# A change to a kernel

A Trainium2 kernel in raw Bass. Each change is traced through the code before it is run; then its result is given, and at the end why.

## The inputs

From the reference program:

~~~python
D_MODEL = 1024
BATCH = 1
SEQ = 256
DEPTH = 2
DEC_BATCH = 8
DEC_SEQ = 4
PAST_LEN = 2048
PAGE_SIZE = 128
GLA_HEADS = 4
GLA_DK = D_MODEL // 2
GLA_DV = D_MODEL
GLA_HDK = GLA_DK // GLA_HEADS
GLA_HDV = GLA_DV // GLA_HEADS
GLA_GATE_RANK = 16
GLA_TAU = 16.0
GLA_CHUNK = 64
GLA_SPLITS = [GLA_DK, 2 * GLA_DK, 2 * GLA_DK + GLA_DV, 2 * GLA_DK + 2 * GLA_DV]
GLA_IN = 2 * GLA_DK + 2 * GLA_DV + GLA_GATE_RANK
D_RNN = 1280
RG_BLOCKS = 8
RG_BLOCK = D_RNN // RG_BLOCKS
CONV_W = 4
RG_C = 8.0
PEER_HEADS = 8
PEER_NKEYS = 128
PEER_N = PEER_NKEYS * PEER_NKEYS
PEER_DQ = 256
PEER_DHALF = PEER_DQ // 2
PEER_TOPK = 16
PEER_TOKEN_BLOCK = 256
EPS = 1e-6
N_GLA = (DEPTH + 1) // 2
N_RG = DEPTH // 2
kernel_name = 'hybrid_gla_rglru_peer_step'
~~~

The reference program's inputs, by name, type and shape:

~~~text
x_prompt: float32 [1, 256, 1024]
x_sample: float32 [8, 4, 1024]
c_prompt: float32 [1, 1024]
c_sample: float32 [8, 1024]
state_gla: float32 [1, 8, 4, 128, 256]
state_rglru_h: float32 [1, 8, 1280]
state_rglru_conv: float32 [1, 8, 3, 1280]
ada_w: float32 [2, 1024, 6144]
ada_b: float32 [2, 6144]
norm_mix_g: float32 [2, 1024]
norm_ffn_g: float32 [2, 1024]
gla_w_in: float32 [1, 1024, 3088]
gla_w_gate2: float32 [1, 16, 512]
gla_b_gate: float32 [1, 512]
gla_onorm_g: float32 [1, 256]
gla_w_out: float32 [1, 1024, 1024]
rg_w_in: float32 [1, 1024, 2560]
rg_conv_w: float32 [1, 4, 1280]
rg_conv_b: float32 [1, 1280]
rg_w_a: float32 [1, 8, 160, 160]
rg_b_a: float32 [1, 1280]
rg_w_x: float32 [1, 8, 160, 160]
rg_b_x: float32 [1, 1280]
rg_lambda: float32 [1, 1280]
rg_w_out: float32 [1, 1280, 1024]
peer_w_q: float32 [2, 1024, 2048]
peer_sub_keys: float32 [2, 8, 2, 128, 128]
peer_u: float32 [2, 16384, 1024]
peer_v: float32 [2, 16384, 1024]
final_norm_g: float32 [1024]
~~~

## The kernel

This version passes the check below. Parts that the changes do not touch are left out, as marked.

~~~python
from contextlib import ExitStack
import concourse.bass as bass
from concourse import mybir
F32 = mybir.dt.float32
F32R = mybir.dt.float32r
U32 = mybir.dt.uint32
BF16 = mybir.dt.bfloat16
ALU = mybir.AluOpType
ACT = mybir.ActivationFunctionType
AX_X = mybir.AxisListType.X
P = 128
D = 1024
KD = D // P
SEQ = 256
NB, NT = 8, 4
# ... lines 16 to 18 left out
HEADS, HDV = 4, 256
CH = 64
NCH = SEQ // CH
# ... lines 22 to 25 left out
PH, TOPK, NKEY = 8, 16, 128
SLOTS = PH * TOPK
TOKS = 4
LATE = SEQ // TOKS
EARLY = NKEY - LATE
POOL_LOWS = 48
POOL_ALL = POOL_LOWS + LATE
# ... lines 33 to 38 stand in the diff
    at = {}
    for n in range(PICKS):
        at.setdefault(first + n * step // 4, []).append(n)
# ... lines 42 to 56 left out
for _name, _n in (("ident", 128), ("iota", 128), ("keep", T), ("causal", CH), ("sample_causal", 32), ("seq_mask", NB)):
# ... lines 58 to 118 left out
def build_step(nc, xt, ct, par, con, ada, gla_in, w_lr, w_gate2, gla_out, wq, keys, u_tab, u_rows, v_tab, rg_in, gates,
               rg_out, rg_tail, gla_state, h_state, conv_state,
               y_out, gla_p_out, gla_s_out, h_out, conv_p_out, conv_s_out):
    with ExitStack() as ctx:
        def sb(name, shape, dt=F32):
            return ctx.enter_context(nc.sbuf_tensor(name, shape, dt))
        def sem(name):
            return ctx.enter_context(nc.semaphore(name))
        hid_split = sb("hid_split", [P, 2 * KD, T], F32R)
        hid_hi, hid_lo = hid_split[:, 0:KD, :], hid_split[:, KD:2 * KD, :]
# ... lines 129 to 139 stand in the diff
        const = sb("const", [P, 2 * P])
        cond = sb("cond", [P, KD, NSEQ])
        coef = sb("coef", [P, KD, NSEQ])
        ada_row = sb("ada_row", [P, P])
        eps = sb("eps", [P, 1])
        arena = sb("arena", [P, NKEY * T])
        x_keep = nc.dram_tensor("x_keep", [P, KD, T], F32).ap()
        def area(at, *dims, dt=F32, parts=P):
            n = 1
            for d in dims:
                n *= d
            v = arena[0:parts, at:at + n]
            if dt != F32:
                v = v.bitcast(dt)
            if len(dims) == 2:
                return v.rearrange("p (a b) -> p a b", a=dims[0])
            if len(dims) == 3:
                return v.rearrange("p (a b c) -> p a b c", a=dims[0], b=dims[1])
            return v
# ... lines 159 to 201 left out
        mult = xb
# ... lines 203 to 217 left out
        onek = area(16384, SLOTS, TOPK)
        pos = area(18688, PH, TOPK, dt=U32)
        pa = area(19072, SLOTS, dt=U32)
        pb = area(19200, SLOTS, dt=U32)
        slot = area(19328, 3, SLOTS)
# ... lines 223 to 226 left out
        idx = area(26688, 16, TOPK, dt=U32)
        best = area(26944, PH, TOPK)
        slot_s = area(27072, 3, PICKS)
# ... lines 230 to 236 stand in the diff
        v_tok_out = area(4096, 4, 512)
        def pcol(name, a=0, b=None):
            lo, hi = PAR_COLS[name]
# ... lines 240 to 243 left out
        ident, iota = ccol("ident"), ccol("iota")
        pu = ctx.enter_context(nc.psum_tensor("pu", [P, 4, 512], F32))
        pm = ctx.enter_context(nc.psum_tensor("pm", [P, 4, 512], F32))
# ... lines 247 to 253 stand in the diff
        cond_in = sem("cond_in")
        const_in = sem("const_in")
        x_in = sem("x_in")
        eps_set = sem("eps_set")
        iota_set = sem("iota_set")
# ... lines 259 to 264 left out
        pu_evac = sem("pu_evac")
# ... lines 266 to 287 left out
        hrep_done = sem("hrep_done")
# ... lines 289 to 309 left out
        (rg_side, conv_vec, conv_own, conv_ready, tanh_ready, exp_a_ready, sqrt_ready, sp_ready, gelu_y, lame_ready, hs_ready,
         gate_evac, gx_ready, h_ready, hg_pool, hg_ready) = [
# ... lines 312 to 321 stand in the diff
        HIGH_BEFORE = {"gla_in": 0, "gla_out": KD + 1, "wq0": 2 * KD + 2, "rg_in": 3 * KD + 3, "rg_out": 4 * KD + 4,
                       "wq1": 5 * KD + 4}
# ... lines 324 to 338 left out
        def u_freed(eng, lay, c):
# ... lines 340 to 343 left out
            else:
                eng.wait_ge(lo_pool, lay * POOL_ALL + POOL_LOWS + c - EARLY + 1)
# ... lines 346 to 367 left out
        def _(sp_):
# ... lines 369 to 371 left out
            for n, name in enumerate(order):
# ... lines 373 to 400 left out
                elif name[:2] == "uv":
# ... lines 402 to 412 left out
                    else:
# ... lines 414 to 420 left out
                        with sp_.Fori(1, LATE // RING) as i:
                            for s in range(RING):
                                sp_.wait_ge(lo_pool, i * 4 + (lay * POOL_ALL + POOL_LOWS + s - 3))
                                sp_.dma_start(raw[:, s, :], u_tab[lay, i * RING + (EARLY + s)]).then_inc(raw_full[s], 16)
# ... lines 425 to 447 left out
        def _(pool):
            def norm_samples(n, lay, j_shift):
# ... lines 450 to 464 left out
                if n == 0:
                    pool.wait_ge(hh_ready, HIGH_BEFORE[NORM_OF[n]] + 3)
                    pool.tensor_tensor(hid_lo[:, :, SEQ:T], hid[:, :, SEQ:T], hid_hi[:, :, SEQ:T].bitcast(F32),
                                       ALU.subtract).then_inc(smp_low, 1)
            def peer_pool(lay):
# ... lines 470 to 478 left out
                def early_low(i, s, slot):
                    pool.wait_ge(hi_done, i * RING + (m0 + s + 1))
                    pool.tensor_tensor(w_lo[:, s % 2, :], raw[:, slot, :], w_hi[:, s % 2, :].bitcast(F32),
                                       ALU.subtract).then_inc(lo_pool, 1)
                for c in range(POOL_LOWS):
                    early_low(0, c, u_load(lay, c)[0])
                def pick(n):
# ... lines 486 to 492 left out
                    pool.indirect_dma_start(picked[b], None, u_rows if n < PICKS else v_rows,
                                            bass.IndirectOffsetOnAxis(ap=pick_id[:, rows:rows + 1], axis=0)).then_inc(picked_in[b], 16)
                pool.wait_ge(sel_ready, lay + 1)
# ... lines 496 to 501 left out
                def late_low(i, c, slot):
                    pool.wait_ge(hi_done, i * 4 + (m0 + EARLY + c + 1))
                    pool.tensor_tensor(w_lo[:, c % 2, :], raw[:, slot, :], w_hi[:, c % 2, :].bitcast(F32),
                                       ALU.subtract).then_inc(lo_pool, 1)
# ... lines 506 to 539 left out
            pool.dma_start(key, keys[0]).then_inc(key_in, 16)
# ... lines 541 to 584 left out
            pool.dma_start(key, keys[1]).then_inc(key_in, 16)
# ... lines 586 to 593 left out
        def _(act):
            own = [0]
            def link(ins):
                own[0] += 1
                ins.then_inc(act_own, 1)
                act.wait_ge(act_own, own[0])
# ... lines 600 to 608 left out
            def ada_half(g, half, acc):
# ... lines 610 to 613 left out
                act.activation(ada_row[:], acc[:, half * P:half * P + P], ACT.Copy).then_inc(ada_row_ready, 1)
# ... lines 615 to 621 left out
            def ada_step(c, acc, turned):
                g, j = ada_job(c)
                if j in ADA_ROW:
                    ada_half(g, ADA_ROW.index(j), acc)
                if j == ADA_BIAS:
                    ada_bias(g, turned)
            def high(s4, s2, full):
                act.wait_ge(raw_full[s4], full)
                act.activation(w_hi[:, s2, :], raw[:, s4, :], ACT.Copy).then_inc(hi_done, 1)
            def project(name, dest, after):
                total, m0, n0 = counts[name], SPLIT[name], STREAM[name]
                def group(i, first):
                    for s in range(2 if first else 0, 4):
                        act.wait_ge(split_used, i * 4 + (m0 + s - 1))
                        if not (first and s < 2):
                            act.activation(dest[:, i * 4 + (s - 2), :], pu[:, (s - 2) % 4, 0:T], ACT.Copy).then_inc(pu_evac, 1)
# ... lines 638 to 642 left out
                for s in range(2):
                    act.wait_ge(split_used, m0 + total - 1 + s)
                    act.activation(dest[:, total - 2 + s, :], pu[:, 2 + s, 0:T], ACT.Copy).then_inc(pu_evac, 1)
                    slot, full = u_load(after, s)
                    high(slot, s, full)
            def next_high(n, c):
# ... lines 649 to 651 left out
                if n == 0:
                    slot, full = mix_load("w", c)
# ... lines 654 to 668 left out
            def norm_high(n, lay, j_shift):
                for kk in range(KD):
                    if kk == (1 if n else 2):
                        act.wait_ge(smp_ready, n + 1)
                        act.activation(hid_hi[:, :, SEQ:T], hid[:, :, SEQ:T], ACT.Copy).then_inc(hh_ready, 1)
# ... lines 674 to 691 left out
            def peer(lay):
# ... lines 693 to 698 left out
                for n in range(9):
                    act.wait_ge(s_ready, lay * 9 + n + 1)
                    act.activation(scor[n // 4][:, 4 * (n % 4):4 * (n % 4) + 4, :],
                                   pm[:, n % 4, :].rearrange("p (a n) -> p a n", a=4), ACT.Copy).then_inc(s_evac, 1)
# ... lines 703 to 709 left out
                def gelu(tile, s):
                    act.activation(acts[:, bass.ds(tile, 1), :], pu[:, s % 4, 0:SEQ].unsqueeze(1),
                                   ACT.Gelu_apprx_tanh).then_inc(pu_evac, 1)
                def gelu_in_place(s):
                    act.activation(pu[:, s % 4, 0:SEQ], pu[:, s % 4, 0:SEQ], ACT.Gelu_apprx_tanh).then_inc(u_gelu, 1)
                def softmax_exp(tt):
                    act.wait_ge(shift_ready, lay * 3 + tt + 1)
                    shifted = slot[:, 2, :] if tt < 2 else slot_s[:, 2, :]
                    act.activation(shifted, shifted, ACT.Exp).then_inc(exp_ready, 1)
                def u_early(c):
                    if c >= 2:
                        act.wait_ge(split_used, m0 + c - 1)
                        slot, full = u_load(lay, c)
                        high(slot, c % 2, full)
                        gelu(c - 2, c - 2)
                    if lay == 0:
                        ada_step(c, ada_acc, ada_turned)
                def times_high(i, c):
                    act.wait_ge(eq_ready, i * 4 + (g0 + c + 1))
# ... lines 729 to 735 stand in the diff
                    for c in range(2):
                        act.wait_ge(split_used, m0 + EARLY + c - 1)
                        gelu(EARLY - 2 + c, c - 2)
# ... lines 739 to 745 stand in the diff
                def u_late(i, c):
                    times_high(i, c + 1)
                    act.wait_ge(split_used, i * 4 + (m0 + EARLY + c + 1))
                    gelu_in_place(c)
                    if lay == 0:
                        slot, full = u_load(0, EARLY + c + 2)
                        high(slot, c % 2, full)
# ... lines 753 to 759 stand in the diff
                    act.wait_ge(split_used, m0 + NKEY + c - 1)
                    if c < 2:
                        gelu_in_place(c - 2)
                    high(c % 4, c % 2, c // 4 * 16 + (full0 + U_LOADS[lay] * 4))
                    if c == 0:
                        act.wait_ge(oh_used, (lay + 1) * LATE)
                        act.wait_ge(w_made, (lay + 1) * LATE)
# ... lines 767 to 775 left out
                def sample_step(c):
                    for n in DOT_SUM_AT.get(c, ()):
                        act.wait_ge(dot_ready, lay * PICKS + n + 1)
                        act.activation(picked[n % GRING], picked[n % GRING], ACT.Copy,
# ... lines 780 to 811 left out
                for half in range(2):
                    act.wait_ge(v_bank, lay * 3 + 2 * half + 1)
                    act.activation(v_tok_out[:, 2 * half, :], pm[:, 2 * half, :], ACT.Copy).then_inc(v_evac_act, 1)
# ... lines 815 to 828 left out
            def evac(n):
# ... lines 830 to 834 left out
                act.activation(dst, pm[0:rows, bank, 0:width], ACT.Copy).then_inc(tr_evac, 1)
            def o_copy(c):
                act.wait_ge(o_ready, c + 1)
                act.activation(o_sq[c], pm[:, O_BANK[c], :], ACT.Square)
                act.activation(o_tok[c], pm[:, O_BANK[c], :], ACT.Copy).then_inc(o_evac, 1)
            def gate_step(j):
                if j == 5:
                    act.wait_ge(lr_ready, 1)
                    act.activation(lr_t, pm[0:RANK, 0, 0:T], ACT.Copy).then_inc(lrt_ready, 1)
# ... lines 844 to 861 left out
            def out_tile(t):
                act.wait_ge(split_used, SPLIT["gla_in"] + t + 1)
                act.activation(proj[:, t, :], pu[:, t % 2, 0:T], ACT.Copy if t < 16 else ACT.Silu).then_inc(pu_evac, 1)
            for j in range(24):
# ... lines 866 to 877 left out
                if j == 20:
# ... lines 879 to 882 left out
                    act.activation(o_s, pu[:, 3, 0:HDV], ACT.Copy).then_inc(os_evac, 1)
# ... lines 884 to 886 left out
                if j == 22:
# ... lines 888 to 892 left out
                    for n in range(2 * NCH + 1):
                        part = o_s if n == 2 * NCH else o_tok[n // 2][:, n % 2 * HDV:n % 2 * HDV + HDV]
                        act.activation(part, part, ACT.Identity, scale=o_root[:, n:n + 1]).then_inc(osc_ready, 1)
# ... lines 896 to 901 left out
            for kk in range(KD):
                if kk == 3:
                    act.wait_ge(og_ready, KD + 2)
                    act.activation(hid_hi[:, :, SEQ:T], gt[:, :, SEQ:T], ACT.Copy).then_inc(hh_ready, 1)
                act.wait_ge(og_ready, OG_AT[kk] + 1)
                act.activation(hid_hi[:, kk, 0:SEQ], gt[:, kk, 0:SEQ], ACT.Copy).then_inc(hh_ready, 1)
# ... lines 908 to 921 left out
            def rg_evac(c):
                act.wait_ge(split_used, m_rg + c + 1)
                act.activation(rows[:, c, :], pu[:, c % 4, 0:T], ACT.Copy if c < 17 else ACT.Gelu_apprx_tanh).then_inc(pu_evac, 1)
# ... lines 925 to 964 left out
            for kk in range(KD):
# ... lines 966 to 971 left out
                act.activation(hid_hi[:, kk, :], yb[:, kk, :], ACT.Copy).then_inc(hh_ready, 1)
# ... lines 973 to 981 left out
        def _(pe):
            mm = pe.matmul
# ... lines 984 to 997 left out
            def ada_chunk(a, slot, full, acc):
                kk = a % KD
                pe.wait_ge(raw_full[slot], full)
# ... lines 1001 to 1004 left out
            def ada_turn(g, half, turned):
                pe.wait_ge(ada_row_ready, 2 * g + half + 1)
                pe.transpose(turned[:, half * P:half * P + P], ada_row[:], ident).then_inc(ada_tr, 1)
# ... lines 1008 to 1020 left out
            def ada_step(c, acc, turned):
                g, j = ada_job(c)
                if j in ADA_AT:
                    a = g * KD + ADA_AT.index(j)
                    if j == ADA_AT[0]:
                        pe.wait_ge(ada_row_ready, 2 * g)
                        pe.wait_ge(mod_ready, g)
                        pe.wait_ge(s_evac, 9)
                        pe.wait_ge(hrep_done, 1)
                    ada_chunk(a, *ada_load(a), acc)
                if j in ADA_TURN:
                    if j == ADA_TURN[0]:
                        pe.wait_ge(mod_ready, g)
                    ada_turn(g, ADA_TURN.index(j), turned)
# ... lines 1035 to 1054 left out
            def peer(lay):
                project(f"wq{lay}", 1 + 2 * lay)
                pe.wait_ge(key_in, 16 * (lay + 1))
                pe.wait_ge(pu_evac, BANKED[f"wq{lay}"] + 16)
                for n in range(9):
                    if n >= 4:
                        pe.wait_ge(s_evac, lay * 9 + n - 3)
                    if n < 8:
                        for a in range(4):
                            hp = 4 * (n % 4) + a
                            last = mm(pm[:, n % 4, a * P:a * P + P], qp[:, hp, (n // 4) * P:(n // 4) * P + P], key[:, hp, :],
                                      start=True, stop=True)
                    else:
                        for hp in range(16):
                            at = hp // 4 * 32
                            last = mm(pm[at:at + 32, 0, (hp % 4) * P:(hp % 4) * P + P], qp[:, hp, SEQ:T], key[:, hp, :],
                                      start=True, stop=True)
                    last.then_inc(s_ready, 1)
                pe.wait_ge(s_evac, lay * 9 + 7)
                for kk in range(KD):
                    for g in range(4):
                        last = mm(pm[g * 32:g * 32 + 32, 1 + kk // 4, kk % 4 * P:kk % 4 * P + P], hid[:, kk, SEQ:T], ident,
# ... lines 1077 to 1079 left out
                m0, n0, u0, l0, g0 = SPLIT[name], lay * NKEY, BANKED[name], LOWS[name], lay * LATE
                def turn_slots(tt):
                    pe.wait_ge(slot_ready, lay * 2 + tt + 1)
# ... lines 1083 to 1094 stand in the diff
                        mm(pu[:, s, 0:SEQ], w_hi[:, s % 2, kk * P:kk * P + P], hid_lo[:, kk, 0:SEQ], start=False, stop=False)
                def u_low(s, s2):
                    for kk in range(KD):
                        last = mm(pu[:, s, 0:SEQ], w_lo[:, s2, kk * P:kk * P + P], hid_hi[:, kk, 0:SEQ], start=False,
# ... lines 1099 to 1109 left out
                def u_late(i, s, first):
                    pe.wait_ge(hi_done, i * 4 + (m0 + EARLY + s + 1))
                    if first:
                        pe.wait_ge(pu_evac, u0 + EARLY + s - 3)
                    else:
                        pe.wait_ge(u_prod, i * 4 + (lay * LATE + s - 3))
                    u_high(s % 4)
                    n = i * 4 + (g0 + s)
# ... lines 1118 to 1129 stand in the diff
                if lay == 0:
                    for c in range(EARLY):
                        ada_step(c, ada_acc, ada_turned)
# ... lines 1133 to 1142 stand in the diff
                        with pe.Fori(first, last) as i:
                            for s in range(4):
                                u_early(i, s)
# ... lines 1146 to 1151 stand in the diff
                        for s in range(4):
                            u_late(i, s, False)
                def v_four(i, first=False, final=False):
                    for s in range(4):
                        pe.wait_ge(lo_done, i * 4 + (l0 + NKEY - POOL_ALL + s + 1))
                        pe.wait_ge(w_ready, i * 4 + (n0 + s + 1))
                        start, stop = first and s == 0, final and s == 3
                        for bank in range(4):
                            out, cols = pm[:, bank, :], slice(bank // 2 * 512, bank // 2 * 512 + 512)
                            tok = slice(bank % 2 * P, bank % 2 * P + P)
                            mm(out, hid_lo[:, s, tok], w_hi[:, s % 2, cols], start=start, stop=False)
                            mm(out, hid_lo[:, 4 + s, tok], w_hi[:, s % 2, cols], start=False, stop=False)
                            last = mm(out, hid_lo[:, s, tok], w_lo[:, s % 2, cols], start=False, stop=stop)
# ... lines 1165 to 1167 left out
                v_four(0, first=True)
# ... lines 1169 to 1389 left out
            def rg_gate(gate):
                pe.wait_ge(conv_ready, 1)
                for c in range(4 * gate, 4 * gate + 4):
                    sg, part = c // 2 % 2, c % 2
                    slot, full = rg_load("g", c)
                    pe.wait_ge(raw_full[slot], full)
                    pairs = GATE_PAIRS[part]
                    for n, (src, dst) in enumerate(pairs):
                        o = gate * RT + sg * HALF + dst
                        first = n == 0 or pairs[n - 1][1] != dst
# ... lines 1400 to 1436 left out
        def _(dve):
            own = [0]
            tt_, ts, stt = dve.tensor_tensor, dve.tensor_scalar, dve.scalar_tensor_tensor
            def link(ins):
                own[0] += 1
                ins.then_inc(vec, 1)
                dve.wait_ge(vec, own[0])
            def bc(v, *shape):
                for axis in range(len(v.shape), len(shape)):
                    v = v.unsqueeze(axis)
                return v.to_broadcast(list(shape))
            def samples(v):
                return v[:, :, SEQ:T].rearrange("p k (b t) -> p k b t", b=NB)
            def low(m, s4, s2, l2=None):
                dve.wait_ge(hi_done, m + 1)
                tt_(w_lo[:, s2 if l2 is None else l2, :], raw[:, s4, :], w_hi[:, s2, :].bitcast(F32), ALU.subtract).then_inc(lo_done, 1)
# ... lines 1453 to 1461 left out
            def moving_low(src, name):
                dve.wait_ge(hh_ready, HIGH_BEFORE[name] + 1)
                tt_(hid_lo[:], src, hid_hi[:].bitcast(F32), ALU.subtract).then_inc(hl_ready, 1)
# ... lines 1465 to 1474 left out
            def norm_apply(n, lay, j_shift):
# ... lines 1476 to 1478 left out
                def low_part(kk):
                    dve.wait_ge(hh_ready, HIGH_BEFORE[name] + kk + (1 if kk < (1 if n else 2) else 2))
                    stt(hid_lo[:, kk, 0:SEQ], hid[:, kk, 0:SEQ], shift(kk), hid_hi[:, kk, 0:SEQ].bitcast(F32),
                        ALU.add, ALU.subtract).then_inc(hl_ready, 1)
                for kk in range(KD):
# ... lines 1484 to 1486 left out
                    if n and kk == 2:
                        dve.wait_ge(hh_ready, HIGH_BEFORE[name] + 2)
                        tt_(hid_lo[:, :, SEQ:T], hid[:, :, SEQ:T], hid_hi[:, :, SEQ:T].bitcast(F32),
                            ALU.subtract).then_inc(smp_low, 1)
# ... lines 1491 to 1502 left out
            def residual(kk, mixed, x_in, lay, j_gate):
                stt(x[:, kk, 0:SEQ], mixed[:, 0:SEQ], mod[:, lay, j_gate, kk, 0:1], x_in[:, kk, 0:SEQ], ALU.mult, ALU.add)
                part = newt[:, kk * 32:kk * 32 + 32]
                link(tt_(part.rearrange("p (b t) -> p b t", b=NB), mixed[:, SEQ:T].rearrange("p (b t) -> p b t", b=NB),
                         bc(mod[:, lay, j_gate, kk, 1:NSEQ], P, NB, NT), ALU.mult))
                tt_(x[:, kk, SEQ:T], x_in[:, kk, SEQ:T], part, ALU.add).then_inc(x_ready, 1)
# ... lines 1509 to 1552 left out
            def decay_scale(part):
# ... lines 1554 to 1564 left out
                if part == 3:
                    decay_terms(3, 1)
                    link(tt_(sp[:, 5, :], sp[:, 5, :], sp[:, 3, :], ALU.mult))
                if part == 4:
# ... lines 1569 to 1571 left out
            def route(lay, tt):
                heads_n = PH if tt < 2 else 2
                slots_n = heads_n * TOPK
                dve.wait_ge(s_evac, lay * 9 + (4, 8, 9)[tt])
                top16(scor[tt], 2 * heads_n, NKEY, val, idx)
                pair = val.rearrange("p (h two) a -> p h two a", two=2)
                if tt == 0:
# ... lines 1579 to 1581 left out
                link(tt_(cand[:, 0:heads_n, :].rearrange("p h (a b) -> p h a b", a=TOPK),
                         bc(pair[:, 0:heads_n, 0, :], P, heads_n, TOPK, TOPK),
                         second_val[:, 0:heads_n].unsqueeze(2).to_broadcast([P, heads_n, TOPK, TOPK]), ALU.add))
# ... lines 1585 to 1590 stand in the diff
                    ALU.subtract).then_inc(shift_ready, 1)
                flat = pos[:, 0:heads_n].rearrange("p h a -> p (h a)")
                ts(pa[:, 0:slots_n], flat, 4, None, ALU.logical_shift_right)
# ... lines 1594 to 1596 left out
                place = iota[:, 0:TOPK].unsqueeze(1).to_broadcast([P, slots_n, TOPK])
                pair_i = idx_f.rearrange("p (h two) a -> p h two a", two=2)
                for which, src in enumerate((pa_f, pb_f)):
                    link(tt_(onek[:, 0:slots_n], bc(src[:, 0:slots_n], P, slots_n, TOPK), place, ALU.is_equal))
                    all_k = onek[:, 0:slots_n].rearrange("p (h k) a -> p h k a", h=heads_n)
# ... lines 1602 to 1619 stand in the diff
                norm_apply(1 + 2 * lay, lay, 3)
                lows(f"wq{lay}", 2)
                for tt in range(3):
                    route(lay, tt)
                name = f"uv{lay}"
                m0, n0, u0, g0, l0 = SPLIT[name], lay * NKEY, BANKED[name], lay * LATE, lay * LATE
                link(ts(pa_f[:, 0:PICKS], slot_s[:, 0, :], float(NKEY), float(lay * NKEY * NKEY), ALU.mult, ALU.add))
                link(tt_(pa_f[:, 0:PICKS], pa_f[:, 0:PICKS], slot_s[:, 1, :], ALU.add))
# ... lines 1628 to 1653 stand in the diff
                def u_late(i, c, first=False, final=0):
                    if final < 2:
                        second_hot(i, c + 1)
                        times_rest(i, c + 1)
                    dve.wait_ge(oh_used, i * 4 + (g0 + c + 1))
                    if first:
                        dve.wait_ge(pu_evac, u0 + EARLY)
# ... lines 1661 to 1666 left out
                    dve.wait_ge(w_made, i * 4 + (g0 + c + 1))
                    dve.wait_ge(u_gelu, i * 4 + (l0 + c + 1))
                    product(i * 4 + (EARLY + c), c)
                def weight_low(tile, n, s):
                    dve.wait_ge(wh_ready, n + 1)
                    tt_(hid_lo[:, 4 + s % 4, 0:SEQ].unsqueeze(1), acts[:, bass.ds(tile, 1), :],
                        hid_lo[:, s % 4, 0:SEQ].bitcast(F32).unsqueeze(1), ALU.subtract).then_inc(w_ready, 1)
# ... lines 1674 to 1678 left out
                def sample_step(c):
# ... lines 1680 to 1685 left out
                    if c == SPROD_AT:
                        link(dve.tensor_reduce(sum4, ident.rearrange("p (g t) -> p t g", g=4), AX_X, ALU.add))
                        dve.wait_ge(sgelu_ready, lay + 1)
                        tt_(pick_wa, pick_g, pick_w, ALU.mult).then_inc(swa_ready, 1)
                    for n in MIX_ADD_AT.get(c, ()):
                        if n:
                            dve.wait_ge(scaled_ready, lay * PICKS + n + 1)
# ... lines 1693 to 1704 stand in the diff
                        u_late(0, c, first=(c == 0), final=c // (LATE - 2))
                else:
                    for c in range(4):
                        u_late(0, c, first=(c == 0))
# ... lines 1709 to 1714 left out
                dve.wait_ge(oh_used, g0 + LATE)
                dve.wait_ge(u_prod, l0 + LATE - 1)
                times_g(0, LATE - 1)
                dve.wait_ge(w_made, g0 + LATE)
# ... lines 1719 to 1731 left out
                part = area(33792, KD, NB * NT)
                link(tt_(part.rearrange(by_seq, b=NB), pu[:, 3, 0:256].rearrange("p (k b t) -> p k b t", k=KD, b=NB),
                         bc(mod[:, lay, 5, :, 1:NSEQ], P, KD, NB, NT), ALU.mult))
                tt_(x[:, :, SEQ:T], x2[:, :, SEQ:T], part, ALU.add).then_inc(xs_ready, 1)
# ... lines 1736 to 1741 left out
                for kk in range(KD):
                    dve.wait_ge(v_turn, lay * KD + kk + 1)
                    stt(x[:, kk, 0:SEQ], v_turned(kk), mod[:, lay, 5, kk, 0:1], x2[:, kk, 0:SEQ], ALU.mult,
# ... lines 1745 to 1752 stand in the diff
            dve.wait_ge(mod_ready, 1)
            norm_coef(0, pcol("mix_g", 0, KD), 0, 0)
            norm_apply(0, 0, 0)
# ... lines 1756 to 1766 left out
            def out_sums(c):
# ... lines 1768 to 1771 left out
                return dve.tensor_reduce(o_sum[:, 2 * c:2 * c + 1], o_sq[c].unsqueeze(1), AX_X, ALU.add)
            def gla_step(j):
# ... lines 1774 to 1812 left out
                if j == 17:
                    dve.wait_ge(sc_ready, 1)
                    for c2 in range(2):
                        tt_(sc[:, c2 * 8:c2 * 8 + 8, :], pm[0:CH, c2, :].rearrange("p (a t) -> p a t", a=8),
                            ccol("causal", CH).unsqueeze(1).to_broadcast([CH, 8, CH]), ALU.mult).then_inc(sc_masked, 1)
# ... lines 1818 to 1864 left out
            for kk in range(KD):
                if kk == 1:
                    dve.wait_ge(hh_ready, hh0 + 4)
                    tt_(hid_lo[:, :, SEQ:T], gt[:, :, SEQ:T], hid_hi[:, :, SEQ:T].bitcast(F32), ALU.subtract).then_inc(og_low, 1)
                dve.wait_ge(hh_ready, hh0 + kk + (1 if kk < 3 else 2))
                tt_(hid_lo[:, kk, 0:SEQ], gt[:, kk, 0:SEQ], hid_hi[:, kk, 0:SEQ].bitcast(F32), ALU.subtract).then_inc(hl_ready, 1)
# ... lines 1871 to 1935 left out
            def turned_low(kk):
                dve.wait_ge(hh_ready, HIGH_BEFORE["rg_out"] + kk + 1)
                tt_(hid_lo[:, kk, :], yb[:, kk, :], hid_hi[:, kk, :].bitcast(F32), ALU.subtract).then_inc(hl_ready, 1)
# ... lines 1939 to 1979 left out
    for name, v in (("ident", np.eye(P)), ("iota", np.tile(np.arange(P), (P, 1))), ("keep", np.tile(keep, (P, 1))),
                    ("causal", np.triu(np.ones((CH, CH)))),
                    ("sample_causal", np.tile(np.triu(np.ones((32, 32))) * (seq_of[:, None] == seq_of[None]), (2, 1))),
                    ("seq_mask", np.tile(seq_of[:, None] == np.arange(NB)[None], (2, 1)))):
# ... lines 1984 to 2035 left out
~~~

## The check

Each version is built for the chip and then run in the instruction-level simulator with its race detector on. The run must end, and the outputs must be finite and agree with the reference within bounds. A version can fail by a data race, a semaphore race, a deadlock, NaN or inf, wrong values, a read of memory that it has not written, or a refusal by the build. The simulator fills memory that was never written with NaN and refuses most reads of bytes that still belong to an earlier tile.

## Change 1, to the kernel above

~~~diff
--- before.py
+++ after.py
@@ -33,6 +33,7 @@
 PICKS = PH // 4 * TOPK
 EXP_AT = ((14, 32, 41), (15, 35, 47))
 TURN_AT = (20, 39)
+LAST_TURN = 55
 GRING = 3
 GUSES = [len(range(b, 2 * PICKS, GRING)) for b in range(GRING)]
 def spread(first, step):
@@ -129,11 +130,11 @@
         raw = sb("raw", [P, RING, D])
         w_hi = sb("w_hi", [P, 2, D], F32R)
         w_lo = sb("w_lo", [P, 2, D], F32R)
-        oh_b = sb("oh_b", [P, NKEY, TOKS], BF16)
-        oh_w = sb("oh_w", [P, 3, NKEY, TOKS], BF16)
-        iota_t = sb("iota_t", [P, NKEY, TOKS], BF16)
-        ident_b = sb("ident_b", [P, P], BF16)
-        oh_eq = sb("oh_eq", [P, NKEY, TOKS], BF16)
+        oh_b = sb("oh_b", [P, TOKS, NKEY], BF16)
+        oh_w = sb("oh_w", [P, 3, TOKS, NKEY], BF16)
+        iota_b = sb("iota_b", [P, NKEY], BF16)
+        part_3 = sb("part_3", [P, SLOTS])
+        oh_eq = sb("oh_eq", [P, TOKS, NKEY], BF16)
         sel_w = sb("sel_w", [P, SEQ])
         mod = sb("mod", [P, 2, 6, KD, NSEQ])
         parm = sb("parm", [P, PAR_N])
@@ -230,7 +231,8 @@
         pick_s = coef[:].rearrange("p k b -> p (k b)")
         pick_id, pick_w = pick_s[:, 0:PICKS].bitcast(U32), pick_s[:, PICKS:2 * PICKS]
         part_f = area(27264, 3, SLOTS)
-        part_b = area(27648, 4 * SLOTS // 2, dt=BF16).rearrange("p (a n) -> p a n", a=4)
+        part_d = [area(27648 + SLOTS * n, SLOTS) for n in range(3)] + [part_3[:]]
+        twice = [w.bitcast(BF16).rearrange("p (n d) -> p n d", d=2) for w in part_d]
         pick_u, pick_g, pick_wa, sum4 = [ada_row[:, n * PICKS:n * PICKS + PICKS] for n in range(4)]
         def v_turned(kk):
             return pu[:, kk % 4, kk // 4 * SEQ:kk // 4 * SEQ + SEQ]
@@ -247,7 +249,9 @@
         idx_f = pm[:, 2, 256:512].rearrange("p (n a) -> p n a", n=16)
         pa_f, pb_f = pm[:, 2, 0:SLOTS], pm[:, 2, SLOTS:2 * SLOTS]
         second_val = pm[:, 2, 0:SLOTS].rearrange("p (h a) -> p h a", h=PH)
-        sel_p = pm[:, 1, :].bitcast(BF16).rearrange("p (a t) -> p a t", a=4)
+        words = [pm[:, 0, 0:SEQ], pm[:, 0, SEQ:2 * SEQ], pm[:, 1, 0:SEQ], pm[:, 1, SEQ:2 * SEQ]]
+        first_p = [pm[:, 1, P:2 * P], pm[:, 1, 3 * P:4 * P]]
+        doubled = [w.bitcast(BF16).rearrange("p (n d) -> p n d", d=2) for w in words]
         ada_acc, ada_turned = pm[:, 3, 0:2 * P], pm[:, 3, 2 * P:4 * P]
         raw_full = [sem(f"raw_full{s}") for s in range(RING)]
         first_in = [sem(f"first_in{n}") for n in range(KD)]
@@ -312,10 +316,10 @@
             sem(n) for n in ("rg_side", "conv_vec", "conv_own", "conv_ready", "tanh_ready", "exp_a_ready", "sqrt_ready",
                              "sp_ready", "gelu_y", "lame_ready", "hs_ready", "gate_evac", "gx_ready", "h_ready", "hg_pool",
                              "hg_ready")]
-        (key_in, s_ready, s_evac, shift_ready, exp_ready, slot_ready, slot_t, sel_ready, oh_hi_ready, oh_lo_ready, oh_used,
+        (key_in, s_ready, s_evac, shift_ready, exp_ready, slot_ready, slot_t, sel_ready, part_turned, oh_hi_ready, oh_lo_ready, oh_used,
          eq_ready, ob_ready, w_made, wh_ready, w_ready, lo_pool, ada_row_ready, ada_tr, mod_ready,
          out_ready, outs_done) = [sem(n) for n in (
-            "key_in", "s_ready", "s_evac", "shift_ready", "exp_ready", "slot_ready", "slot_t", "sel_ready",
+            "key_in", "s_ready", "s_evac", "shift_ready", "exp_ready", "slot_ready", "slot_t", "sel_ready", "part_turned",
             "oh_hi_ready", "oh_lo_ready", "oh_used", "eq_ready", "ob_ready", "w_made", "wh_ready",
             "w_ready", "lo_pool", "ada_row_ready", "ada_tr", "mod_ready", "out_ready", "outs_done")]
         LOW_BEFORE = {"gla_in": 0, "gla_out": KD, "wq0": 2 * KD, "rg_in": 3 * KD, "rg_out": 4 * KD, "wq1": 5 * KD}
@@ -729,7 +733,7 @@
                     if lay or c:
                         act.wait_ge(oh_used, i * 4 + (g0 + c))
                     for t in range(TOKS):
-                        last = act.activation(oh_w[:, 0, :, t], oh_eq[:, :, t], ACT.Copy,
+                        last = act.activation(oh_w[:, 0, t, :], oh_eq[:, t, :], ACT.Copy,
                                               scale=sel_w[:, bass.ds(i * 16 + (c * TOKS + t), 1)])
                     last.then_inc(oh_hi_ready, 1)
                 def late_start():
@@ -739,7 +743,7 @@
                         slot, full = u_load(lay, EARLY + c)
                         high(slot, c, full)
                         if lay == 0:
-                            ada_step(EARLY + c, pm[:, 0, :], pm[:, 0, 2 * P:4 * P])
+                            ada_step(EARLY + c, ada_acc, ada_turned)
                         if c == 0:
                             act.wait_ge(sel_ready, lay + 1)
                             times_high(0, 0)
@@ -753,7 +757,7 @@
                     else:
                         high((c + 2) % 4, c % 2, i * 16 + (full0 + EARLY * 4 + (c + 2) // 4 * 16))
                     if lay == 0:
-                        ada_step(EARLY + c + 2, pm[:, 0, :], pm[:, 0, 2 * P:4 * P])
+                        ada_step(EARLY + c + 2, ada_acc, ada_turned)
                 def weight_high(tile, s):
                     act.activation(hid_lo[:, s % 4, 0:SEQ].unsqueeze(1), acts[:, bass.ds(tile, 1), :], ACT.Copy).then_inc(wh_ready, 1)
                 def v_step(c):
@@ -1083,12 +1087,12 @@
                     if tt == 0:
                         pe.wait_ge(s_evac, lay * 9 + 9)
                     pe.wait_ge(hrep_done, lay + 1)
-                    if lay == 0:
-                        pe.wait_ge(iota_set, 2)
-                    for a in range(4):
-                        pe.transpose(sel_p[:, a, tt * P:tt * P + P], part_b[:, a, :], ident_b[:])
-                    last = pe.transpose(pm[:, 0, tt * P:tt * P + P], part_f[:, 0, :], ident)
-                    last.then_inc(slot_t, 1)
+                    for a in range(4 - tt):
+                        pe.transpose(words[a][:, tt * P:tt * P + P], part_d[a], ident)
+                    pe.transpose(first_p[tt], part_f[:, 0, :], ident).then_inc(slot_t, 1)
+                def turn_last():
+                    pe.wait_ge(sel_ready, lay + 1)
+                    pe.transpose(words[3][:, P:2 * P], part_d[3], ident).then_inc(part_turned, 1)
                 def u_high(s):
                     for kk in range(KD):
                         mm(pu[:, s, 0:SEQ], w_hi[:, s % 2, kk * P:kk * P + P], hid_hi[:, kk, 0:SEQ], start=(kk == 0), stop=False)
@@ -1118,12 +1122,12 @@
                     pe.wait_ge(ob_ready, n + 1)
                     pe.wait_ge(oh_hi_ready, n + 1)
                     pe.wait_ge(oh_lo_ready, n + 1)
-                    if not (first and s < 2):
-                        pe.wait_ge(w_made, n - 1)
+                    if not (first and s < 1):
+                        pe.wait_ge(w_made, n)
                     for t in range(TOKS):
-                        out = pm[:, 2 + s % 2, t * P:t * P + P]
+                        out = pm[:, 2, t * P:t * P + P]
                         for part in range(3):
-                            last = mm(out, oh_b[:, :, t], oh_w[:, part, :, t], start=(part == 0), stop=(part == 2))
+                            last = mm(out, oh_b[:, t, :], oh_w[:, part, t, :], start=(part == 0), stop=(part == 2))
                     last.then_inc(oh_used, 1)
                     pe.wait_ge(lo_pool, i * 4 + (lay * POOL_ALL + POOL_LOWS + s + 1))
                     u_low(s % 4, s % 2)
@@ -1133,10 +1137,11 @@
                         u_early(0, c, c < POOL_LOWS)
                         if c in TURN_AT:
                             turn_slots(TURN_AT.index(c))
+                        if c == LAST_TURN:
+                            turn_last()
                     pe.wait_ge(mod_ready, 8)
-                    pe.wait_ge(sel_ready, 1)
                     for n in range(LATE):
-                        ada_step(EARLY + n, pm[:, 0, :], pm[:, 0, 2 * P:4 * P])
+                        ada_step(EARLY + n, ada_acc, ada_turned)
                         u_late(0, n, n < 4)
                 else:
                     for first, last, tt in ((0, 5, 0), (5, 11, 1)):
@@ -1146,6 +1151,8 @@
                         turn_slots(tt)
                     for c in range(44, EARLY):
                         u_early(c // 4, c % 4, c < POOL_LOWS)
+                        if c == LAST_TURN:
+                            turn_last()
                     for s in range(4):
                         u_late(0, s, True)
                     with pe.Fori(1, LATE // 4) as i:
@@ -1585,6 +1592,7 @@
                 top16(cand, heads_n, 256, best, pos)
                 if tt == 1:
                     dve.wait_ge(slot_t, lay * 2 + tt)
+                    dve.tensor_copy(sel_w[:, 0:P], first_p[0])
                 sl = slot if tt < 2 else slot_s
                 by_head = sl[:, 2, :].rearrange("p (h a) -> p h a", h=heads_n)
                 tt_(by_head, best[:, 0:heads_n], best[:, 0:heads_n, 0:1].to_broadcast([P, heads_n, TOPK]),
@@ -1602,18 +1610,19 @@
                     link(tt_(all_k, all_k, pair_i[:, 0:heads_n, which, :].unsqueeze(2).to_broadcast(
                         [P, heads_n, TOPK, TOPK]), ALU.mult))
                     link(dve.tensor_reduce(sl[:, which, :], onek[:, 0:slots_n], AX_X, ALU.add))
+                if tt < 2:
+                    for which in range(2):
+                        dve.tensor_copy(twice[which], bc(slot[:, which, :], P, SLOTS, 2))
                 dve.wait_ge(exp_ready, lay * 3 + tt + 1)
                 link(dve.tensor_reduce(ssum[:, 0, 0:heads_n], by_head, AX_X, ALU.add))
                 link(dve.reciprocal(ssum[:, 1, 0:heads_n], ssum[:, 0, 0:heads_n]))
                 link(tt_(by_head, by_head, bc(ssum[:, 1, 0:heads_n], P, heads_n, TOPK), ALU.mult))
                 if tt < 2:
-                    dve.tensor_copy(part_b[:, 0:2, :], slot[:, 0:2, :])
-                    link(dve.tensor_copy(part_b[:, 2, :], slot[:, 2, :]))
-                    link(dve.tensor_copy(part_f[:, 0, :], part_b[:, 2, :]))
-                    link(tt_(part_f[:, 1, :], slot[:, 2, :], part_f[:, 0, :], ALU.subtract))
-                    link(dve.tensor_copy(part_b[:, 2, :], part_f[:, 1, :]))
-                    link(dve.tensor_copy(part_f[:, 2, :], part_b[:, 2, :]))
-                    tt_(part_b[:, 3, :], part_f[:, 1, :], part_f[:, 2, :], ALU.subtract).then_inc(slot_ready, 1)
+                    link(dve.tensor_copy(twice[2][:, :, 0], slot[:, 2, :]))
+                    dve.tensor_copy(part_f[:, 0, :], twice[2][:, :, 0])
+                    link(tt_(part_f[:, 1, :], slot[:, 2, :], twice[2][:, :, 0], ALU.subtract))
+                    link(dve.tensor_copy(twice[2], bc(part_f[:, 1, :], P, SLOTS, 2)))
+                    tt_(twice[3], bc(part_f[:, 1, :], P, SLOTS, 2), twice[2], ALU.subtract).then_inc(slot_ready, 1)
             def peer(lay):
                 norm_coef(1 + 2 * lay, pcol("ffn_g", lay * KD, lay * KD + KD), lay, 3)
                 norm_inverse(1 + 2 * lay)
@@ -1628,26 +1637,30 @@
                 dve.tensor_copy(pick_id, pa_f[:, 0:PICKS])
                 dve.tensor_copy(pick_w, slot_s[:, 2, :]).then_inc(ids_ready, 1)
                 dve.wait_ge(slot_t, lay * 2 + 2)
-                dve.tensor_copy(sel_w[:], pm[:, 0, 0:SEQ]).then_inc(sel_ready, 1)
-                def selected(i, c, part):
-                    return sel_p[:, part, bass.ds(i * 16 + c * TOKS, TOKS)].unsqueeze(1).to_broadcast([P, NKEY, TOKS])
+                dve.tensor_copy(sel_w[:, P:2 * P], first_p[1]).then_inc(sel_ready, 1)
+                numbers = iota_b[:].rearrange("p (x d) -> p x d", d=2).unsqueeze(1).to_broadcast([P, TOKS, NKEY // 2, 2])
+                def of_tokens(i, c, which):
+                    return doubled[which][:, bass.ds(i * 16 + c * TOKS, TOKS), :].unsqueeze(2).to_broadcast(
+                        [P, TOKS, NKEY // 2, 2])
+                def by_two(tile):
+                    return tile.rearrange("p t (x d) -> p t x d", d=2)
                 def first_hot(i, c):
                     if lay or c:
                         dve.wait_ge(oh_hi_ready, i * 4 + (g0 + c))
                         dve.wait_ge(oh_lo_ready, i * 4 + (g0 + c))
-                    tt_(oh_eq[:], iota_t[:], selected(i, c, 0), ALU.is_equal).then_inc(eq_ready, 1)
+                    tt_(by_two(oh_eq[:]), numbers, of_tokens(i, c, 0), ALU.is_equal).then_inc(eq_ready, 1)
                 def second_hot(i, c):
                     if lay or c:
                         dve.wait_ge(oh_used, i * 4 + (g0 + c))
-                    tt_(oh_b[:], iota_t[:], selected(i, c, 1), ALU.is_equal).then_inc(ob_ready, 1)
+                    tt_(by_two(oh_b[:]), numbers, of_tokens(i, c, 1), ALU.is_equal).then_inc(ob_ready, 1)
                 def times_rest(i, c):
                     dve.wait_ge(eq_ready, i * 4 + (g0 + c + 1))
                     for part in (1, 2):
-                        last = tt_(oh_w[:, part], oh_eq[:], selected(i, c, part + 1), ALU.mult)
+                        last = tt_(by_two(oh_w[:, part]), by_two(oh_eq[:]), of_tokens(i, c, part + 1), ALU.mult)
                     last.then_inc(oh_lo_ready, 1)
                 def times_g(i, c):
                     four = acts[:, :, bass.ds(i * 16 + c * TOKS, TOKS)]
-                    tt_(four, four, pm[:, 2 + c % 2, :].rearrange("p (t i) -> p i t", t=TOKS), ALU.mult).then_inc(w_made, 1)
+                    tt_(four, four, pm[:, 2, :].rearrange("p (t i) -> p i t", t=TOKS), ALU.mult).then_inc(w_made, 1)
                 def product(tile, s):
                     one = acts[:, bass.ds(tile, 1), :]
                     tt_(one, one, pu[:, s % 4, 0:SEQ].unsqueeze(1), ALU.mult).then_inc(u_prod, 1)
@@ -1693,12 +1706,13 @@
                             if n > 1:
                                 dve.wait_ge(mix_added, lay * (PICKS - 1) + n - 1)
                             tt_(mix_acc, mix_acc, picked[(PICKS + n) % GRING], ALU.add).then_inc(mix_added, 1)
-                dve.wait_ge(iota_set, 2)
+                dve.wait_ge(iota_set, 1)
                 first_hot(0, 0)
                 second_hot(0, 0)
-                times_rest(0, 0)
                 for c in range(POOL_LOWS, EARLY):
                     low(m0 + c, u_load(lay, c)[0], c % 2)
+                dve.wait_ge(part_turned, lay + 1)
+                times_rest(0, 0)
                 first_hot(0, 1)
                 if lay == 0:
                     for c in range(LATE - 1):
@@ -1745,8 +1759,7 @@
                         ALU.add).then_inc(x_ready, 1)
             dve.wait_ge(consts_in, 32)
             dve.wait_ge(const_in, 16)
-            dve.tensor_copy(ident_b[:], ident).then_inc(iota_set, 1)
-            dve.tensor_copy(iota_t[:], bc(iota, P, NKEY, TOKS)).then_inc(iota_set, 1)
+            dve.tensor_copy(iota_b[:], iota).then_inc(iota_set, 1)
             dve.wait_ge(x_in, 16)
             norm_inverse(0)
             mods(0, 1)
~~~

### Trace

1. Hunks in order.
   - `LAST_TURN = 55` is added.
   - SBUF: `oh_b`, `oh_w`, `oh_eq` become token-major; `iota_t` and `ident_b` go; `iota_b` and `part_3` come.
   - `part_b` becomes `part_d`/`twice`: three 128-word areas at 27648 plus `part_3`.
   - `sel_p` becomes `words`, `doubled` and `first_p` in pm banks 0 and 1.
   - Semaphore `part_turned` is added.
   - ACT: index order in `times_high`; late `ada_step` moves from bank 0 to bank 3.
   - PE: `turn_slots` is rewritten and `turn_last` added; selection matmuls use bank 2 only, with `w_made, n`; `sel_ready` wait removed.
   - DVE: `route`, the one-hot builders, `times_g`, the order before the late loop, and the `iota_set` count.

2. Space and extents. `oh_*` keep their byte counts. 1024 + 256 bytes leave and 256 + 512 arrive, so SBUF shrinks. `part_d` ends at 27648 + 384 = 28032, while `part_b` ended at 27904. Does anything live in 27904..28032? The printed areas nearby are `part_f` (27264..27648) and `part` at 33792. Lines 203 to 217 and 223 to 226 are left out, so an overlap there cannot be excluded. None is printed.

3. Packing. Each bf16 value is stored twice in one 32-bit word, and the word is transposed as fp32 through `ident`. Output `words[a]` and input `part_d[a]` are both fp32. The PSUM page says a transpose writes the input dtype uncast. Could a word be NaN? Indices are 0 to 127, weights are at most 1 and residues are small, so the upper half is an ordinary exponent. A pair of -0.0 is 0x80008000, a subnormal; kept or flushed, it still reads back as a zero of no consequence. The odd and even halves of `doubled` are the same value.

4. Writers before readers in `route`. `link(dve.tensor_copy(twice[2][:, :, 0], slot[:, 2, :]))` writes half the words. The next two lines read only `[:, :, 0]`. Then `link(dve.tensor_copy(twice[2], bc(...)))` fills both halves before `twice[3]` reads them. `part_f[:, 1, :]` is linked. `twice[0]` and `twice[1]` copy `slot[:, which, :]`, whose reduce was linked. No unwritten byte reaches PE: `slot_ready` is on the last op, and the earlier DVE ops precede it on a strict FIFO.

5. PSUM aliasing. `first_p[0]` is pm[:,1,128:256], the same bytes as `words[2][:, P:2P]`; `first_p[1]` is `words[3][:, P:2P]`.
   - Turn 0 writes columns 0:128 of words 0 to 3 and then `first_p[0]`, with `slot_t` on that last transpose.
   - Turn 1 writes columns 128:256 of words 0 to 2, destroying `first_p[0]`. Was it copied? DVE waits `slot_t` ≥ 1 in route 1, copies to `sel_w[:, 0:P]`, and only later raises `slot_ready` to 2, which turn 1 awaits.
   - `first_p[1]` is copied before `sel_ready`, and `turn_last` waits on exactly that.

   For layer 1 the numbers are 3, 4 and `sel_ready` 2, by the same lines.

6. Is `part_d[3]` still intact at `turn_last`? Only routes 0 and 1 write `twice[3]`. Route 1 rewrites it after `slot_t` ≥ 1, so turn 0 has read it. Layer 1's route 0 comes after DVE waited `part_turned` ≥ 1. Since `part_3` lies outside the arena, reuse of the arena after `sel_ready` cannot touch it. Words 0 to 2 are turned before `slot_t` 2, hence before `sel_ready`.

7. Bank collisions. `turn_last` writes bank 1; `first_hot(0,0)` and `second_hot(0,0)` read `doubled[0]` and `doubled[1]`, both in bank 0. `times_rest` reads bank 1 after `dve.wait_ge(part_turned, lay + 1)`. Score and hrep contents of banks 0 and 1 are behind `s_evac` 9 and `hrep_done`. Late ada now writes bank 3, where the selection matmuls no longer write, so banks 0 and 1 stay intact for all 64 steps. This also covers the removed `pe.wait_ge(sel_ready, 1)`: its bank-0 write is gone.

8. Ada in bank 3 throughout. PE and ACT pass the same `ada_acc, ada_turned`; the first chunk of a group waits `ada_row_ready, 2 * g` and `mod_ready, g`, so reuse by late groups is ordered as in early ones. The interior waits of `ada_half` are left out.

9. Deadlock at c = 55? PE waits `sel_ready`, but `u_early(55)` already needs DVE low 55, which stands after `sel_ready` in DVE order. DVE then issues lows 48 to 63. Low 63 needs `hi_done` from ACT, which needs PE progress past 55; `turn_last` has everything it waits on, so PE continues. DVE reaches `part_turned` after low 63, long after PE can raise it. In layer 1 the range 44..63 contains 55, so the turn is issued once there too.

10. Single bank 2. Step n now waits `w_made` ≥ n, that is `times_g(n-1)`.
    - n = 0: no wait; bank 2's `pa_f` readers precede `ob_ready` 1 on DVE.
    - n = 1: needs `w_made` 1; DVE's `u_late(0)` does `second_hot(1)` and `times_rest(1)`, then waits `oh_used` 1 and `pu_evac` u0+64. ACT's `late_start` supplies the latter from early `split_used`, with no need of PE step 1.
    - n = 30: `product(29)` needs `u_gelu` 30, from `split_used` of step 29, which PE passed.
    - n = 63: `w_made` 63 comes from `u_late(62)`; then `times_g(0, 63)` follows `oh_used` 64.

    Lines 1661 to 1666 hold the `times_g` call and are left out, but `wait_ge(w_made, i*4+(g0+c+1))` before `product` places it inside `u_late(c)`. In layer 1, i = 1, s = 0 gives n = 68 and a wait for 68, consistent with `g0` = 64. Nothing printed makes a cycle.

11. Operand legality. `numbers`, `of_tokens` and `by_two` are all [128, 4, 64, 2], three free dims each. Only `of_tokens` is in PSUM, so the one-PSUM-input limit in the PSUM page holds; bf16 reads at 4-byte words are element-aligned. All outputs are SBUF. Matmul operands `oh_b[:, t, :]` and `oh_w[:, part, t, :]` are [128, 128], the same product as before with token-major storage. Every writer uses the new order: ACT `oh_w[:, 0, t, :]`, DVE `by_two(oh_w[:, part])`.

12. Counts. `iota_set` is raised once and waited at 1; PE's wait for 2 left with `ident_b`. `sel_w` is rewritten in layer 1 after layer 0's `oh_used` 64, so ACT has finished reading it.

13. Weighing: the riskiest new access is turn 1 overwriting `first_p[0]`, closed by the copy placed before `slot_ready`; next is the single bank 2, closed by `pe.wait_ge(w_made, n)`. The remaining doubt is the unseen arena neighbour of 27904..28032. The forecast is that the version passes.

Verdict before the run: it passes the check (chance of passing: 84 in 100).

### Result

The version passed the check. It also gave the right result on a Trainium2 chip.

## Why change 1 passed

A near version failed with a data race:

~~~text
PsumBankConflict: PSUM bank conflict (core 0): Activation READ(pu) and the earlier PE WRITE(pu) both use PSUM bank 0, partitions 0-31, and nothing orders them: the earlier instruction is PE instruction #2182 and engine Activation is only synchronized with PE instructions through #2181.
Prior Instruction I-8116 :  PE Matmult wait:S[hrep_done]>=1 out=[dt.float32@pu_set+256:[[2048, 128], [1, 128]]] in=[dt.float32@const_set:[[256, 128], [1, 128]], dt.float32@arena_set+27648:[[36864, 128], [1, 128]]] start_tensor_calc=True stop_tensor_calc=True is_transpose=True tile_size=(128, 128) tile_position=(0, 0) 
[cut]
~~~

From that version to this one (the hunks that bear on the fault; 8 others are left out):

~~~diff
--- before.py
+++ after.py
@@ -248,5 +250,6 @@
         pa_f, pb_f = pm[:, 2, 0:SLOTS], pm[:, 2, SLOTS:2 * SLOTS]
         second_val = pm[:, 2, 0:SLOTS].rearrange("p (h a) -> p h a", h=PH)
-        words = [pu[:, 0, SEQ:2 * SEQ], pu[:, 1, SEQ:2 * SEQ], pm[:, 1, 0:SEQ], pm[:, 1, SEQ:2 * SEQ]]
+        words = [pm[:, 0, 0:SEQ], pm[:, 0, SEQ:2 * SEQ], pm[:, 1, 0:SEQ], pm[:, 1, SEQ:2 * SEQ]]
+        first_p = [pm[:, 1, P:2 * P], pm[:, 1, 3 * P:4 * P]]
         doubled = [w.bitcast(BF16).rearrange("p (n d) -> p n d", d=2) for w in words]
         ada_acc, ada_turned = pm[:, 3, 0:2 * P], pm[:, 3, 2 * P:4 * P]
@@ -741,5 +744,5 @@
                         high(slot, c, full)
                         if lay == 0:
-                            ada_step(EARLY + c, pm[:, 0, :], pm[:, 0, 2 * P:4 * P])
+                            ada_step(EARLY + c, ada_acc, ada_turned)
                         if c == 0:
                             act.wait_ge(sel_ready, lay + 1)
@@ -755,5 +758,5 @@
                         high((c + 2) % 4, c % 2, i * 16 + (full0 + EARLY * 4 + (c + 2) // 4 * 16))
                     if lay == 0:
-                        ada_step(EARLY + c + 2, pm[:, 0, :], pm[:, 0, 2 * P:4 * P])
+                        ada_step(EARLY + c + 2, ada_acc, ada_turned)
                 def weight_high(tile, s):
                     act.activation(hid_lo[:, s % 4, 0:SEQ].unsqueeze(1), acts[:, bass.ds(tile, 1), :], ACT.Copy).then_inc(wh_ready, 1)
@@ -1085,8 +1088,10 @@
                         pe.wait_ge(s_evac, lay * 9 + 9)
                     pe.wait_ge(hrep_done, lay + 1)
-                    for a in range(4):
-                        pe.transpose(words[a][:, tt * P:tt * P + P], part_d[:, a, :], ident)
-                    last = pe.transpose(pm[:, 0, tt * P:tt * P + P], part_f[:, 0, :], ident)
-                    last.then_inc(slot_t, 1)
+                    for a in range(4 - tt):
+                        pe.transpose(words[a][:, tt * P:tt * P + P], part_d[a], ident)
+                    pe.transpose(first_p[tt], part_f[:, 0, :], ident).then_inc(slot_t, 1)
+                def turn_last():
+                    pe.wait_ge(sel_ready, lay + 1)
+                    pe.transpose(words[3][:, P:2 * P], part_d[3], ident).then_inc(part_turned, 1)
                 def u_high(s):
                     for kk in range(KD):
@@ -1118,8 +1123,8 @@
                     pe.wait_ge(oh_hi_ready, n + 1)
                     pe.wait_ge(oh_lo_ready, n + 1)
-                    if not (first and s < 2):
-                        pe.wait_ge(w_made, n - 1)
+                    if not (first and s < 1):
+                        pe.wait_ge(w_made, n)
                     for t in range(TOKS):
-                        out = pm[:, 2 + s % 2, t * P:t * P + P]
+                        out = pm[:, 2, t * P:t * P + P]
                         for part in range(3):
                             last = mm(out, oh_b[:, t, :], oh_w[:, part, t, :], start=(part == 0), stop=(part == 2))
@@ -1585,4 +1593,5 @@
                 if tt == 1:
                     dve.wait_ge(slot_t, lay * 2 + tt)
+                    dve.tensor_copy(sel_w[:, 0:P], first_p[0])
                 sl = slot if tt < 2 else slot_s
                 by_head = sl[:, 2, :].rearrange("p (h a) -> p h a", h=heads_n)
@@ -1652,5 +1661,5 @@
                 def times_g(i, c):
                     four = acts[:, :, bass.ds(i * 16 + c * TOKS, TOKS)]
-                    tt_(four, four, pm[:, 2 + c % 2, :].rearrange("p (t i) -> p i t", t=TOKS), ALU.mult).then_inc(w_made, 1)
+                    tt_(four, four, pm[:, 2, :].rearrange("p (t i) -> p i t", t=TOKS), ALU.mult).then_inc(w_made, 1)
                 def product(tile, s):
                     one = acts[:, bass.ds(tile, 1), :]
~~~

The case is decided by the PSUM page's rule, which the message applies: two engines may not use one PSUM bank and quadrant unordered, even on disjoint columns.

In the near version `words[0]` was `pu[:, 0, SEQ:2 * SEQ]`. The message's PE write, `pu_set+256` from `arena_set+27648`, is the first transpose of turn 0, layer 0. That turn follows early step 20, whose product is in `pu[:, 0, 0:SEQ]`. The Activation read is likely `gelu(20, 20)`. Its wait, `act.wait_ge(split_used, m0 + c - 1)` at c = 22, covers step 20's matmuls but not the transposes issued after them. That fits "only synchronized with PE instructions through #2181", the write being #2182.

Here `words` lies in `pm` banks 0 and 1, which the early gelu never reads. Turn 0 is ordered behind their former contents by `s_evac` 9 and `hrep_done`. Those banks stay free because late `ada_step` uses `ada_acc, ada_turned` in bank 3 and the selection product keeps to bank 2, guarded by `pe.wait_ge(w_made, n)`. `first_p[0]`, sharing bank 1 with `words[2]`, is copied to `sel_w` before turn 1 overwrites it.

The trace in hindsight. Step 7 decided it, with step 5 for the shared bytes: the words stay in banks 0 and 1, away from ada and the selection product. Step 7 does not mention route's PSUM workspace; it lies in bank 2, so turns in banks 0 and 1 do not meet it.

In step 10 the middle trip names `product(29)`; for n = 30 the preceding one is `product(28)`, with `u_gelu` 29, since `times_g` for 29 comes before `product(29)`. The conclusion is unaffected.

Step 9's need of low 55, step 10's place of the `times_g` call and step 8's interior waits rest on left-out lines. The clean run settles, for that run, step 2's doubt over 27904..28032 and step 9's deadlock question.

To carry over. When transposes are moved into spare columns of a PSUM bank, check which other engine is still reading that bank in the same quadrants, and whether its wait covers the new writes and not only the earlier matmuls.
